# A change to a kernel

A Trainium2 kernel in raw Bass. Each change is traced through the code before it is run; then its result is given, and at the end why.

## The inputs

From the reference program:

~~~python
D_MODEL = 1024
BATCH = 1
SEQ = 256
DEPTH = 2
MIX_WIDTH = D_MODEL
M_HEADS = 4
M_HEAD_DIM = (MIX_WIDTH // 2) // M_HEADS
M_WIDTH = M_HEADS * M_HEAD_DIM
A_HEADS = 8
A_HEAD_DIM = (MIX_WIDTH - M_WIDTH) // A_HEADS
A_WIDTH = A_HEADS * A_HEAD_DIM
D_FF = 4 * D_MODEL
CONV_WIDTH = 5
M_CHUNK = 64
DILATED_PATTERNS = ((128, 1), (512, 4), (2048, 16))
BAND_BLOCK = 64
ROPE_THETA = 10000.0
NORM_EPS = 1e-6
NEG_INF = -1e30
IN_SPLITS = (M_WIDTH, M_WIDTH, M_WIDTH, M_WIDTH, 2 * M_HEADS, 2 * M_HEADS, A_WIDTH, A_WIDTH, A_WIDTH)
IN_WIDTH = 4 * M_WIDTH + 4 * M_HEADS + 3 * A_WIDTH
N_MIXERS = 2
POOL_WINDOWS = (2, 4, 8, 16)
POOL_GROUPS = len(POOL_WINDOWS)
POOL_GROUP_DIM = D_MODEL // POOL_GROUPS
N_HEADS = 16
N_KV_GROUPS = 4
HEADS_PER_GROUP = N_HEADS // N_KV_GROUPS
HEAD_DIM = D_MODEL // N_HEADS
Q_DIM = N_HEADS * HEAD_DIM
KV_DIM = N_KV_GROUPS * HEAD_DIM
N_BRANCHES = 3
IN_PROJ_DIM = Q_DIM + 2 * N_BRANCHES * KV_DIM + N_BRANCHES * N_HEADS
CMP_STRIDE = 16
def setup_inputs(seed=0):
    out = dict(first_inputs(seed))
    for name, value in second_inputs(seed + 1).items():
        if name != "x":
            out[name + "_2"] = value
    return out
def setup_inputs(seed=0):
    import zlib
    import numpy as np
    out = dict(_drawn_inputs(seed))
    spreads = {}
    factors = {'gate_i_b': 8.0,
     'head_norm_g': 3.848,
     'nsa_pe_k_2': 8.0,
     'nsa_w1_k_2': 3.085,
     'nsa_w2_k_2': 3.171,
     'nsa_pe_v_2': 3.909}
    for name, (base, spread) in spreads.items():
        noise = np.random.default_rng([zlib.crc32(name.encode()), seed]).standard_normal(out[name].shape)
        drawn = base * np.exp(spread * noise) if base else spread * noise
        out[name] = __import__('jax').numpy.asarray(drawn.astype(out[name].dtype))
    for name, factor in factors.items():
        out[name] = (out[name] * factor).astype(out[name].dtype)
    return out
~~~

## The kernel

This version passes the check below. Parts that the changes do not touch are left out, as marked.

~~~python
import contextlib
import math
from contextlib import ExitStack
from dataclasses import dataclass
import numpy as np
import concourse.bass as bass
from concourse import mybir
F32 = mybir.dt.float32
F32R = mybir.dt.float32r
I32 = mybir.dt.int32
ALU = mybir.AluOpType
ACT = mybir.ActivationFunctionType
AX = mybir.AxisListType
P = 128
S = 256
D = 1024
KB = D // P
# ... lines 18 to 76 left out
        self.last = (None, 0)
class Signal:
    def __init__(self, sem, order=None):
        self.sem, self.order = sem, order
        self.n, self.count, self.at, self.more, self.key = 0, 0, {}, {}, None
        self.told = {}
        self.begun = self.ended = None
    def up(self, *key, by=1):
        self.count += 1
        key = key or (f"event {self.count}",)
        by += self.more.get(key, 0)
        self.n += by
        self.at[key] = self.n
        self.key = key
        if self.order is not None:
            self.order.last = (self.sem, self.n)
        return self.sem, by
    def of(self, *key):
        if key in self.told:
            other, event = self.told[key]
            return other.sem, other.at.get(event, 0)
        return self.sem, self.at.get(key, 0)
    def tell(self, key, other, *event):
        self.told[key] = other, event
    def mark(self, *key):
        self.at[key] = self.n
# ... lines 103 to 107 left out
        self.begun, self.key = self.n, None
    def second_side(self):
        self.ended, self.n, self.key = (self.n, self.key), self.begun, None
    def join(self):
        n, key = self.ended
# ... lines 113 to 118 left out
    def then_inc(self, sem, by):
        return self
class Counting:
    def one(self, *a, **k):
        return Blank()
    wait_ge = dma_start = matmul = transpose = activation = tensor_tensor = one
# ... lines 125 to 138 left out
    def wait_ge(self, sem, value):
        if value > self.seen.get(sem, 0):
            self.e.wait_ge(sem, value)
            self.seen[sem] = value
# ... lines 143 to 150 left out
        last = [s.order.last if s.order is not None else None for s in self.signals]
# ... lines 152 to 200 left out
class Banks:
    def __init__(self, psum, emptied):
        self.psum, self.emptied = psum, emptied
        self.of = {}
        self.restart()
    def restart(self):
        self.n, self.use = 0, {}
    def hold(self, e, b, *use):
        before = self.use.get(b)
# ... lines 210 to 212 left out
        self.use[b] = use
        self.of[use] = b
        return self.psum[:, b, :]
    def note(self, b, *use):
        self.use[b] = use
    def settle(self, *use):
        self.n, self.use = 0, {b: use for b in range(8)}
    def take(self, e, *use):
        b = self.n % 4
        self.n += 1
        return self.hold(e, b, *use)
    def next(self, e, *use):
        return self.hold(e, self.n % 4, *use)
    def get(self, *use):
        return self.psum[:, self.of[use], :]
# ... lines 228 to 233 left out
    def cols(key, a):
        n = a.shape[1]
        kk = 4 if n > 256 else 8
        for k0 in range(0, KB, kk):
            add((*key, k0 // kk), a[k0 * P:(k0 + kk) * P], kk, n)
# ... lines 239 to 267 left out
    for kind in ("k", "v"):
# ... lines 269 to 281 left out
def build(nc, d, out, tables):
    at, cons_cols, units, place = tables
    dense = len(units) - N_EXP * d["experts"].shape[1]
    with ExitStack() as ctx:
        def sem(name):
            return ctx.enter_context(nc.semaphore(name))
        def sb(name, cols, dt=F32, rows=P):
            return ctx.enter_context(nc.sbuf_tensor(name, [rows, cols], dt))
        psum = ctx.enter_context(nc.psum_tensor("psum", [P, 8, 512], F32))
# ... lines 291 to 298 left out
        HTH = sb("HTH", 8 * S, F32R)[:].rearrange("p (b j s) -> p b j s", b=2, j=4)
        HTL = sb("HTL", 8 * S, F32R)[:].rearrange("p (b j s) -> p b j s", b=2, j=4)
        XA = XT[:].rearrange("p (h k s) -> p h k s", h=2, k=KB)
        XTH, XTL = XA[:, 0], XA[:, 1]
        XP = XT[:].rearrange("p (k s) -> p k s", k=KB)
        XM = XT[:].rearrange("p (k s h) -> p h k s", k=KB, h=2)
# ... lines 305 to 316 left out
        filled, used = Signal(sem("s_filled")), Signal(sem("s_used"))
        a_order, v_order = Order(), Order()
        a_bank, a_done = Signal(sem("s_a_bank"), a_order), Signal(sem("s_a_done"), a_order)
        v_bank, v_done = Signal(sem("s_v_bank"), v_order), Signal(sem("s_v_done"), v_order)
        high, low = Signal(sem("s_high")), Signal(sem("s_low"))
        p_done = Signal(sem("s_p_done"))
        banks = Banks(psum, (a_bank, v_bank))
# ... lines 324 to 329 left out
        ident = C("ident")
# ... lines 331 to 351 left out
        def A(a, n):
            return AR[:, a:a + n]
        def two(r):
            return r.rearrange("p (t n) -> p t n", t=2)
        def tile(t):
            return slice(t * P, t * P + P)
# ... lines 358 to 372 left out
        def hi_lo(u):
            k, n = units[u]
            h = (u % NHL) * UNIT
            return [t[:, h:h + k * n].rearrange("p (k n) -> p k n", k=k) for t in (HI, LO)]
        def split_hi(e, n=1):
            for u in range(e.u, min(e.u + n, len(units))):
                m = units[u][0] * units[u][1]
                h = (u % NHL) * UNIT
                e.wait_ge(*landed(u))
                e.wait_ge(*used.of(u - NHL))
                e.activation(HI[:, h:h + m], slot(u), ACT.Copy).then_inc(*high.up(u))
            e.u += n
        def split_lo(e, n=1):
            for u in range(e.u, min(e.u + n, len(units))):
                m = units[u][0] * units[u][1]
                h = (u % NHL) * UNIT
                e.wait_ge(*high.of(u))
                e.tensor_tensor(LO[:, h:h + m], slot(u), HI[:, h:h + m].bitcast(F32),
                                ALU.subtract).then_inc(*low.up(u))
            e.u += n
        def products(e, out_ap, pairs, start, stop):
            for n, (a, b) in enumerate(pairs):
                ins = e.matmul(out_ap, lhsT=a, rhs=b, start=start and n == 0,
                               stop=stop and n == len(pairs) - 1)
            return ins
        def next_units(e, key, n):
            assert place[key] == e.u, (key, e.u)
            e.u += n
            return range(e.u - n, e.u)
        def col_part(e, use, t, u, i, last, kinds, a, x_ready):
            hv, lv = hi_lo(u)
# ... lines 404 to 407 left out
            if kinds[t] == P:
                xh, xl = [z[:, i * kk:i * kk + kk, a:a + P] for z in
                          ((XTH, XTL) if u < dense else (XM[:, 0], XM[:, 1]))]
                first = [(z[:, k], hv[:, k, :]) for k in range(kk) for z in (xh, xl)]
            else:
                xh = XP[:, i * kk:i * kk + kk, 2 * a:2 * a + P]
                first = [(xh[:, k], hv[:, k, :]) for k in range(kk)]
            e.wait_ge(*high.of(u))
            products(e, bank[:, 0:n], first, i == 0, False)
            e.wait_ge(*low.of(u))
            ins = products(e, bank[:, 0:n], [(xh[:, k], lv[:, k, :]) for k in range(kk)], False, last)
            if t == len(kinds) - 1:
                ins.then_inc(*used.up(u))
# ... lines 421 to 424 left out
        def cols(e, use, key, kinds, x_ready, swap=0, at=None, mid=None):
            nt = len(kinds)
            kk = units[place[(*key, 0)]][0]
            n = KB // kk
            for t in range(nt):
                banks.hold(e, at[t], *use, t) if at else banks.take(e, *use, t)
            for i in range(n):
                u, = next_units(e, (*key, i), 1)
                for t in range(nt):
                    col_part(e, use, t, u, i, i == n - 1, kinds, (t ^ swap) * P, x_ready)
                if mid and i in mid:
                    mid[i]()
        def cols_by_tile(e, use, key, kinds, x_ready, swap=0, at=None, between=None):
            nt = len(kinds)
            n = KB // units[place[(*key, 0)]][0]
            for t in range(nt):
                banks.hold(e, at[t], *use, t) if at else banks.take(e, *use, t)
            us = next_units(e, (*key, 0), n)
            for t in range(nt):
                for i, u in enumerate(us):
# ... lines 445 to 450 stand in the diff
                e.wait_ge(*w)
            e.wait_ge(*high.of(u))
            for nh in range(2):
                products(e, banks.get(*use, t, nh), [
                    (z[:, hb, 2 * i + k, tile(t)], hv[:, k, half(nh)]) for k in range(2)
                    for z in ((HTH, HTL) if kinds[t] == P else (HTH,))], first and i == 0, False)
            e.wait_ge(*low.of(u))
            for nh in range(2):
# ... lines 459 to 461 left out
                if (t, nh) == (len(kinds) - 1, 1):
                    ins.then_inc(*used.up(u))
# ... lines 464 to 467 left out
        def rows(e, use, key, hb, acc, first, stop, kinds, h_ready):
# ... lines 469 to 476 left out
            us = next_units(e, (*key, 0), n)
# ... lines 478 to 485 left out
        def x_ready(name):
            return lambda t, k: [v_bank.of(name, "cols", t, k // 4 * 4)]
        def few(e, use, key, x_ready):
# ... lines 489 to 491 left out
            hv, lv = hi_lo(u)
# ... lines 493 to 495 left out
            e.wait_ge(*high.of(u))
            products(e, bank[0:n, 0:S], [(hv[:, i, :], z[:, i, :]) for i in range(KB)
                                         for z in (XTH, XTL)], True, False)
            e.wait_ge(*low.of(u))
            ins = products(e, bank[0:n, 0:S], [(lv[:, i, :], XTH[:, i, :]) for i in range(KB)],
                           False, True)
            ins.then_inc(*used.up(u))
            filled.tell(use, used, u)
        def few_evict(e, use, key):
# ... lines 505 to 507 left out
            e.activation(TG[0:n, :], banks.get(*use)[0:n, 0:S], ACT.Copy).then_inc(*a_bank.up(*use))
# ... lines 509 to 526 left out
        def turn_rows(e, name, t, src, ready, wait=0, rest=1, b=None):
# ... lines 528 to 537 left out
        def cols_hi(e, name, t):
            for k0 in range(0, KB, 4):
                e.wait_ge(*filled.of(name, "cols", t, k0))
                e.wait_ge(*a_order.last)
                e.activation(XTH[:, k0:k0 + 4, tile(t)],
                             banks.get(name, "cols", t, k0).rearrange("p (k s) -> p k s", k=4),
                             ACT.Copy).then_inc(*a_done.up(name, "cols", t, k0))
        def cols_lo(e, name, t):
            for k0 in range(0, KB, 4):
                e.wait_ge(*a_done.of(name, "cols", t, k0))
                e.wait_ge(*v_order.last)
                e.tensor_tensor(XTL[:, k0:k0 + 4, tile(t)],
                                banks.get(name, "cols", t, k0).rearrange("p (k s) -> p k s", k=4),
                                XTH[:, k0:k0 + 4, tile(t)].bitcast(F32),
                                ALU.subtract).then_inc(*v_bank.up(name, "cols", t, k0))
# ... lines 553 to 695 left out
        def att_turned(e, a, n):
# ... lines 697 to 701 left out
            e.activation(a.PT2[:, n % 2, 0:m], banks.get(a.name, "t", n)[:, 0:m],
                         ACT.Copy).then_inc(*a_bank.up(a.name, "t", n))
# ... lines 704 to 745 left out
        def rope(e, src, dst, nh, cos, sin, tmp, src_at, *use):
# ... lines 747 to 759 left out
            e.tensor_tensor(o1, o1, t[:, :, 32:64], ALU.subtract).then_inc(*v_done.up())
            e.wait_ge(*v_order.last)
            e.tensor_tensor(o2, o2, t[:, :, 0:32], ALU.add).then_inc(*v_done.up("rope", *use))
        def project_out_tensor(e, use, key, y_ready, tile1):
            for nh in range(2):
                cols_by_tile(e, (use, nh), (key, nh), BOTH, y_ready, at=[BA[nh], BA[2 + nh]],
                             between=tile1 if nh == 0 else None)
# ... lines 767 to 779 left out
                *v_bank.up(use, "down", t, nh))
        BOTH = P, P
        GS = A(4096, 2048).rearrange("p (b t n) -> p b t n", b=2, t=2)
        GG, HS = two(A(10752, 1024)), two(A(2048, 512))
# ... lines 784 to 790 stand in the diff
                cols(e, (use, "up", c), (key, "up", c), kinds, ready, swap)
            if gated:
                cols(e, (use, "gate", c), (key, "gate", c), kinds, ready, swap)
        def net_up_scalar(e, use, c, n, kinds, gated):
            hb = c % 2
            for t, kind in enumerate(kinds):
# ... lines 797 to 803 stand in the diff
        def net_gate_scalar(e, use, c, kinds):
            if PACK in kinds:
                t = len(kinds) - 1
                e.wait_ge(*filled.of(use, "gate", c, t))
                e.wait_ge(*a_order.last)
                e.activation(GG[:, c % 2, :], banks.get(use, "gate", c, t),
                             ACT.Copy).then_inc(*a_bank.up(use, "gate", c, t))
        def net_up_vector(e, use, c, n, kinds, gated):
            hb = c % 2
            for t, kind in enumerate(kinds):
# ... lines 814 to 818 left out
                if gated:
                    e.wait_ge(*filled.of(use, "gate", c, t))
                    e.tensor_tensor(g, g, banks.get(use, "gate", c, t)[:, 0:n],
                                    ALU.mult).then_inc(*v_bank.up(use, "gate", c, t))
                else:
# ... lines 824 to 829 stand in the diff
                    e.wait_ge(*a_bank.of(use, "up", c, t))
                    e.wait_ge(*a_bank.of(use, "gate", c, t))
                    for g, src in enumerate((GS[:, hb, t, :], GG[:, hb, :])):
                        for j in range(4):
                            o = (g * 4 + j) * PACK
                            ins = e.matmul(bank[:, o:o + PACK], lhsT=src[:, tile(j)], rhs=C("pairs"),
                                           start=True, stop=True)
                else:
                    e.wait_ge(*(v_bank if gated else v_done).of(use, "gate", c, t))
# ... lines 839 to 846 stand in the diff
                if kind == PACK:
                    e.wait_ge(*a_order.last)
                    e.activation(HS[:, hb, :], bank[:, 0:256], ACT.Silu).then_inc(
                        *a_done.up(use, "silu", c, t))
                else:
                    if c >= 2:
                        e.wait_ge(*filled.of(use, "downed", c - 2))
                    e.wait_ge(*a_order.last)
                    e.activation(HTH[:, hb, 0:nb, tile(t)],
                                 bank[:, 0:n].rearrange("p (j s) -> p j s", j=nb),
                                 ACT.Copy).then_inc(*a_done.up(use, "turn", c, t))
            between()
            if PACK in kinds:
                t = len(kinds) - 1
                e.wait_ge(*v_bank.of(use, "turn", c, t))
                if c >= 2:
                    e.wait_ge(*filled.of(use, "downed", c - 2))
# ... lines 864 to 871 stand in the diff
                    e.wait_ge(*a_done.of(use, "silu", c, t))
                    e.wait_ge(*v_order.last)
                    e.tensor_tensor(HS[:, hb, :], HS[:, hb, :], bank[:, 256:512],
                                    ALU.mult).then_inc(*v_bank.up(use, "turn", c, t))
                else:
                    xh = HTH[:, hb, 0:nb, tile(t)]
                    e.wait_ge(*a_done.of(use, "turn", c, t))
                    e.wait_ge(*v_order.last)
                    e.tensor_tensor(HTL[:, hb, 0:nb, tile(t)],
                                    bank[:, 0:n].rearrange("p (j s) -> p j s", j=nb),
                                    xh.bitcast(F32), ALU.subtract).then_inc(
                        *v_bank.up(use, "turn", c, t))
            between()
            if PACK in kinds:
                t = len(kinds) - 1
                hi, lo = packed_cols(hb, t)
                e.wait_ge(*a_done.of(use, "turn", c, t))
# ... lines 889 to 897 stand in the diff
            rows(e, (use, "down"), (key, "down", c), c % 2, acc, c == 0, c == last, kinds, ready)
            filled.tell((use, "downed", c), used, place[(key, "down", c, 0)] + n - 1)
        def net_tensor(e, use, key, chunks, kinds, gated, acc, ready, swap=0, tile1=None, mid=None):
            n = len(chunks)
            for c in range(n):
                net_up_tensor(e, use, key, c, kinds, gated, ready, swap, tile1)
                if mid and c in mid:
                    mid[c]()
# ... lines 906 to 915 stand in the diff
                n += 1
            return n
        def net_scalar(e, use, key, chunks, kinds, gated, tile1=None, mid=None):
            n, nt = len(chunks), len(kinds)
            if kinds == (PACK,):
                return few_scalar(e, use, key, chunks, mid)
            for c in range(n):
# ... lines 923 to 929 left out
                else:
                    split_hi(e, k)
                    net_up_scalar(e, use, c, chunks[c][1], kinds, gated)
                if gated:
                    split_hi(e, parts_of((key, "gate", c)))
                if mid and c in mid:
                    mid[c]()
                if gated:
                    net_gate_scalar(e, use, c, kinds)
                d = parts_of((key, "down", c - 2)) if c >= 2 else 0
# ... lines 940 to 949 stand in the diff
            n, kinds, early = len(chunks), (PACK,), 0
            for c in range(n):
                split_hi(e, parts_of((key, "up", c)) - early)
                net_up_scalar(e, use, c, chunks[c][1], kinds, True)
                split_hi(e, parts_of((key, "gate", c)))
# ... lines 955 to 969 left out
        def net_vector(e, use, key, chunks, kinds, gated, tile1=None, mid=None):
# ... lines 971 to 973 left out
            for c in range(n):
# ... lines 975 to 981 left out
                if gated:
                    split_lo(e, parts_of((key, "gate", c)))
                net_up_vector(e, use, c, chunks[c][1], kinds, gated)
                if nt == 2 and c == 0 and not gated:
                    split_lo(e, k - 1)
                if mid and c in mid:
                    mid[c]()
                d = parts_of((key, "down", c - 2)) if c >= 2 else 0
# ... lines 990 to 999 stand in the diff
            n, kinds, early = len(chunks), (PACK,), 0
            for c in range(n):
                split_lo(e, parts_of((key, "up", c)) - early)
                split_lo(e, parts_of((key, "gate", c)))
# ... lines 1004 to 1017 left out
        PADW = S + 4
        pad = A(0, 8 * PADW).rearrange("p (b s) -> p b s", b=8)
        kz = A(2080, 2048).rearrange("p (b h s) -> p b h s", b=4, h=2)
        qk = A(2080, 2048).rearrange("p (b s) -> p b s", b=8)
        mv, mo = two(A(4128, 1024)), two(A(5152, 1024))
        aq, ak = two(A(6176, 1024)), two(A(7200, 1024))
        qks = two(A(0, 2048))
        av = two(A(8224, 1024))
        qT = A(9248, 1024).rearrange("p (b s) -> p b s", b=4)
        Y = two(A(10272, 2048))
        W2 = two(A(12320, 2048))
        W4 = A(12320, 2048).rearrange("p (t n) -> p t n", t=4)
        PT2 = two(A(14368, 1024))
# ... lines 1031 to 1049 stand in the diff
            e.wait_ge(s_cons, 16)
            e.wait_ge(*v_done.of("forget", l))
            up, lo, on = C("upper"), C("lower"), C("ones")
            for t, dr, pairs in ((0, 0, [(up, 0)]), (1, 0, [(on, 0), (up, 1)]),
                                 (1, 1, [(lo, 1)]), (0, 1, [(lo, 0), (on, 1)])):
                for n, (m, s) in enumerate(pairs):
# ... lines 1056 to 1130 left out
        def hybrid_tensor(e, l, x_at):
            n1, n2, yn = f"n1.{l}", f"n2.{l}", f"y.{l}"
            xr = x_ready(n1)
            if l == 0:
                idle_first(e, 3)
            turn_rows(e, n1, 0, lambda k: ROWS[:, 0, tile(k)], rows_of(n1, 0), rest=l)
            def second_rows():
                turn_rows(e, n1, 1, lambda k: ROWS[:, 1, tile(k)], rows_of(n1, 1), wait=l, rest=l, b=BA[0])
            if l == 0:
# ... lines 1140 to 1151 stand in the diff
            idle(e, 1)
            scores_tensor(e, l)
            cols(e, ("ak", l), ("ak", l), BOTH, xr, mid={0: lambda: ml_turn_tensor(e, l, 0),
                                                      1: lambda: ml_gather_tensor(e, l, 0)})
            spread_sums_tensor(e, l, 1)
            idle(e, 1)
            cols(e, ("av", l), ("av", l), BOTH, xr, mid={0: lambda: ml_turn_tensor(e, l, 1),
# ... lines 1159 to 1169 left out
            def y_tile(t):
                ready = v_done.of("scaled", l), v_bank.of(("att", l), "y", 0, t, 0)
                turn_rows(e, yn, t, lambda k: Y[:, t, tile(k)], lambda nh: [ready[nh]], rest=1)
            y_tile(0)
            project_out_tensor(e, ("po", l), f"out{l}", x_ready(yn), lambda: y_tile(1))
            turn_rows(e, n2, 0, lambda k: ROWS[:, 0, tile(k)], rows_of(n2, 0))
            net_tensor(e, f"ff{l}", f"ff{l}", UP_CHUNKS, BOTH, False, BA, x_ready(n2),
                       tile1=lambda: turn_rows(e, n2, 1, lambda k: ROWS[:, 1, tile(k)],
                                               rows_of(n2, 1), wait=1, b=BA[0]))
        def evict(e, use, t, dst, n=512, f=ACT.Copy):
# ... lines 1180 to 1193 stand in the diff
            e.wait_ge(*a_order.last)
            e.activation(q4, q4, ACT.Silu).then_inc(*a_done.up("silu", l, part))
        def forget_scalar(e, l):
            ab, ex, ln = (two(sm(16, "forget", i)) for i in range(3))
# ... lines 1198 to 1223 left out
        def ml_turned(e, l, n):
            k0, k1 = ML_KEYS[n]
            m = 2 * (k1 - k0)
            for hp in range(2):
# ... lines 1228 to 1231 left out
                e.activation(PT2[:, hp, 0:m], banks.get("mt", l, n, hp)[:, 0:m],
                             ACT.Copy).then_inc(*a_bank.up("mt", l, n, hp))
        def hybrid_scalar(e, l, x_at):
# ... lines 1235 to 1243 left out
                rms_squares(e, n1, 1, x_at)
            rms_root(e, n1, 1)
            if l == 0:
                split_hi(e, AHEAD)
# ... lines 1248 to 1266 stand in the diff
            for t in range(2):
                evict(e, ("mo", l), t, mo[:, t, :], f=ACT.Sigmoid)
            split_hi(e, 2)
            silu_scalar(e, l, 1)
# ... lines 1271 to 1282 left out
            for t in range(2):
                e.wait_ge(*filled.of("qT", l, t))
                e.wait_ge(*a_order.last)
                e.activation(qT[:, :, tile(t)],
                             banks.get("qT", l, t).rearrange("p (k s) -> p k s", k=4),
                             ACT.Copy).then_inc(*a_bank.up("qT", l, t))
            ml_turned(e, l, 2)
            for t in range(2):
# ... lines 1291 to 1293 left out
                e.activation(kz[0:64, :, 0, tile(t)],
                             banks.get("kz", l, t).rearrange("p (k s) -> p k s", k=4)[0:64],
                             ACT.Copy).then_inc(*a_bank.up("kz", l, t))
# ... lines 1297 to 1313 left out
        def conv_vector(e, l, part, hf):
            for j in range(part * 4 + hf * 2, part * 4 + hf * 2 + 2):
                e.wait_ge(*a_bank.of("pad", l, part, 1))
# ... lines 1317 to 1320 left out
                for k in range(1, 5):
                    e.wait_ge(*v_order.last)
                    e.scalar_tensor_tensor(
                        qk[:, j, :], pad[:, j, k:k + S], cw[:, l, j, k:k + 1], qk[:, j, :], ALU.mult,
                        ALU.add).then_inc(*v_done.up("conv", l, part, hf, j, k))
            v_done.mark("conv", l, part, hf)
        def gates_vector(e, l):
# ... lines 1328 to 1347 left out
            e.scalar_tensor_tensor(LF, f, 0.0, ln, ALU.min,
                                   ALU.subtract).then_inc(*v_done.up("forget", l))
        def sums_vector(e, l):
# ... lines 1351 to 1355 left out
            e.tensor_tensor(CC, G[:, :, 0:8], BB, ALU.subtract).then_inc(*v_done.up("cc", l))
# ... lines 1357 to 1360 left out
        def ml_weigh(e, l, n):
# ... lines 1362 to 1379 left out
            e.tensor_tensor(en, nm, BB[:, qt, dr * 4:dr * 4 + 4],
                            ALU.subtract).then_inc(*v_done.up("ml_en", l, n))
# ... lines 1382 to 1455 left out
        def hybrid_vector(e, l, source):
# ... lines 1457 to 1475 left out
            e.memset(pad[:, :, 0:2], 0.0).then_inc(*v_done.up())
            e.wait_ge(*v_order.last)
            e.memset(pad[:, :, PADW - 2:PADW], 0.0).then_inc(*v_done.up("padded", l))
# ... lines 1479 to 1574 left out
        def pool_scalar(e):
# ... lines 1576 to 1579 left out
            for kp in range(2):
                e.wait_ge(*filled.of("px", 1, kp))
                e.wait_ge(*a_order.last)
                e.activation(PX[:, kp * 4:kp * 4 + 4, tile(1)],
                             banks.get("px", 1, kp).rearrange("p (k s) -> p k s", k=4),
                             ACT.Copy).then_inc(*a_bank.up("px", 1, kp))
# ... lines 1586 to 1635 left out
        HID = A(15360, 128)
# ... lines 1637 to 1668 left out
        def compress_tensor(e, kind, hf):
# ... lines 1670 to 1677 left out
            e.wait_ge(*low.of(u))
# ... lines 1679 to 1682 left out
            if hf:
                ins.then_inc(*used.up(u))
                filled.tell(("hid", kind), used, u)
        def compress2_tensor(e, kind):
# ... lines 1687 to 1690 left out
            e.wait_ge(*low.of(u))
            for n in range(2):
                ins = e.matmul(bank[:, 0:64], lhsT=HID, rhs=w2[n], start=n == 0, stop=n == 1)
            ins.then_inc(*used.up(u))
# ... lines 1695 to 1724 left out
        def sparse_tensor(e):
            xr = x_ready("l1")
# ... lines 1727 to 1762 left out
        def blocks_scalar(e, kind):
# ... lines 1764 to 1767 left out
            e.activation(CBH[:, kind, :, 60:62], pe3, ACT.Copy).then_inc(*a_done.up("pe", kind))
            for gp in range(2):
                for hv, _, src in block_views(kind, gp):
                    e.wait_ge(*filled.of("blocks", kind, gp))
                    e.wait_ge(*a_order.last)
                    e.activation(hv, src, ACT.Copy).then_inc(*a_done.up("blocks", kind, gp))
        def block_views(kind, gp):
            pv = banks.get("blocks", kind, gp).rearrange("p (g n r c) -> p g n r c", g=2, n=16, r=8)
            out = []
            for c in range(2):
                ps = slice(64 * c, 64 * c + 64)
                for a in range(2):
                    hv, lv = [z[ps, kind, 8 * a:8 * a + 8, gp * 30:gp * 30 + 30].rearrange(
# ... lines 1781 to 1783 left out
        def sparse_scalar(e):
# ... lines 1785 to 1790 left out
            for t in range(2):
                for kind in range(2):
                    for h in range(2):
                        e.wait_ge(*filled.of("kvc", 2, t))
                        e.wait_ge(*a_order.last)
                        e.activation(
# ... lines 1797 to 1799 left out
                            ACT.Copy).then_inc(*(a_bank.up("kvc", 2, t) if (kind, h) == (1, 1)
                                                 else a_done.up()))
                a_done.tell(("kcd", t), a_bank, "kvc", 2, t)
            for t in range(2):
                for k0 in (0, 4):
                    e.wait_ge(*filled.of("nqT", t, k0))
                    e.wait_ge(*a_order.last)
                    e.activation(NqT[:, k0:k0 + 4, tile(t)],
                                 banks.get("nqT", t, k0).rearrange("p (k s) -> p k s", k=4),
                                 ACT.Copy).then_inc(*a_bank.up("nqT", t, k0))
# ... lines 1810 to 1813 left out
            for kind in range(2):
                for t in range(2):
# ... lines 1816 to 1818 left out
                    e.activation(KZ[kind][0:64, :, 0, tile(t)],
                                 banks.get("KZ", kind, t).rearrange("p (k s) -> p k s", k=4)[0:64],
                                 ACT.Copy).then_inc(*a_bank.up("KZ", kind, t))
# ... lines 1822 to 1827 left out
            def hidden(kind):
                hv = HID.rearrange("p (g n) -> p g n", g=4)[:, :, 0:15]
# ... lines 1830 to 1838 left out
            def turn_c(qt):
                e.wait_ge(*filled.of("tc", qt))
                e.wait_ge(*a_order.last)
                e.activation(PTC[:, qt, 0:512], banks.get("tc", qt), ACT.Copy).then_inc(
# ... lines 1843 to 1852 left out
        def blocks_vector(e, kind):
# ... lines 1854 to 1856 left out
            e.tensor_tensor(CBL[:, kind, :, 60:62], pe3, CBH[:, kind, :, 60:62].bitcast(F32),
                            ALU.subtract).then_inc(*v_done.up())
            for gp in range(2):
                for i, (hv, lv, src) in enumerate(block_views(kind, gp)):
                    e.wait_ge(*a_done.of("blocks", kind, gp))
                    e.wait_ge(*v_order.last)
                    e.tensor_tensor(lv, src, hv.bitcast(F32), ALU.subtract).then_inc(
                        *(v_bank.up("blocks", kind, gp) if i == 3 else v_done.up()))
        def hidden_vector(e, kind):
            pc = sm(1, "pc")
            bank = banks.get("hid", kind)
            hv = HID.rearrange("p (g n) -> p g n", g=4)[:, :, 0:15]
# ... lines 1869 to 1881 left out
        def hidden_silu(e, kind):
            hv = HID.rearrange("p (g n) -> p g n", g=4)[:, :, 0:15]
# ... lines 1884 to 1909 left out
        def weigh_c_vector(e, qt):
# ... lines 1911 to 1921 left out
            e.tensor_tensor(w3, w3, bc3(mx, 32), ALU.subtract).then_inc(*v_done.up("wc", qt))
# ... lines 1923 to 1956 left out
        def sparse_heads(e, kind, qt):
# ... lines 1958 to 1964 left out
            for hb in range(2):
                y = NTM[:, 0:512] if kind else NY[:, qt, half(hb)]
                e.wait_ge(*v_order.last)
                e.tensor_tensor(
                    y.rearrange("p (h c) -> p h c", h=8),
                    banks.get("nsa", "y", kind, qt, hb).rearrange("p (h c) -> p h c", h=8),
                    bc3(L[:, hb * 8:hb * 8 + 8], 64), ALU.mult).then_inc(
                    *v_bank.up("nsa", "y", kind, qt, hb))
                if kind:
                    e.wait_ge(*v_order.last)
                    e.tensor_tensor(NY[:, qt, half(hb)], NY[:, qt, half(hb)], y,
                                    ALU.add).then_inc(*v_done.up("ny", qt, hb))
# ... lines 1977 to 2109 left out
        def fetched_hi(e, name, t, w):
            for k0 in range(0, KB, 4):
# ... lines 2112 to 2114 left out
                e.activation(XM[:, 0, k0:k0 + 4, t * P:t * P + w], bank[:, :, 0:w],
                             ACT.Copy).then_inc(*a_done.up(name, "cols", t, k0))
        def fetched_lo(e, name, t, w):
            for k0 in range(0, KB, 4):
                bank = banks.get(name, "cols", t, k0).rearrange("p (k s) -> p k s", k=4)
                xh, xl = (XM[:, i, k0:k0 + 4, t * P:t * P + w] for i in range(2))
                e.wait_ge(*a_done.of(name, "cols", t, k0))
                e.wait_ge(*v_order.last)
                e.tensor_tensor(xl, bank[:, :, 0:w], xh.bitcast(F32),
                                ALU.subtract).then_inc(*v_bank.up(name, "cols", t, k0))
# ... lines 2125 to 2172 left out
        def turn_lists_scalar(e, x, side):
# ... lines 2174 to 2176 left out
            e.activation(PB[:, x % 2, 0:nt, :],
                         banks.get("lists", x, side)[:, 0:nt * S].rearrange("p (t n) -> p t n", t=nt),
                         ACT.Copy).then_inc(*a_bank.up("lists", x, side))
        def scatter_scalar(e, x, st, acc, side):
            for nh in range(2):
                e.wait_ge(*expert_done(x))
                e.wait_ge(*a_order.last)
                e.activation(YE[:, st, half(nh)], psum[:, acc[nh], :],
                             ACT.Copy).then_inc(*a_bank.up("ye", x, st, side, nh))
# ... lines 2186 to 2229 left out
        def route_vector(e):
# ... lines 2231 to 2241 left out
            e.tensor_copy(LG, two(banks.get(*turned)[:, 0:16])).then_inc(*v_bank.up(*turned))
# ... lines 2243 to 2258 left out
            e.tensor_tensor(CMB, LG, bc3(mx, 8), ALU.subtract).then_inc(*v_done.up("shifted"))
# ... lines 2260 to 2262 left out
            e.scalar_tensor_tensor(KEY, bank[:, 16:24], 8.0, idx, ALU.mult,
                                   ALU.subtract).then_inc(*v_done.up())
# ... lines 2265 to 2303 left out
        def slots_vector(e, x, side):
            w = WIDTH[0 if side == "first" else side][x]
            for t in range(2):
                e.wait_ge(*v_order.last)
                e.tensor_scalar(PL[:, x % 2, t, 0:w], C("iota")[:, 0:w], AT[:, t, x:x + 1], -1.0,
                                ALU.subtract, ALU.is_equal).then_inc(
# ... lines 2310 to 2508 left out
~~~

## The check

Each version is built for the chip and then run in the instruction-level simulator with its race detector on. The run must end, and the outputs must be finite and agree with the reference within bounds. A version can fail by a data race, a semaphore race, a deadlock, NaN or inf, wrong values, a read of memory that it has not written, or a refusal by the build. The simulator fills memory that was never written with NaN and refuses most reads of bytes that still belong to an earlier tile. The race detector takes semaphore waits and drains, with what follows from them, as order. Queue order serves between TensorE's matmuls and transposes, except in the row-tile case below; on another engine it does not order a compute instruction's write after an earlier compute instruction's read, whatever the distance. It also counts as data races, when nothing orders them, two engines on one PSUM bank and 32-partition quadrant, reads included; two matmuls from different row tiles of one tiling mode into one bank and quadrant; and two Pool instructions in which different Q7 cores both read or both write the same 16 partitions, the cores being counted from each operand's start partition. A wait on an engine's compute instruction covers its earlier compute instructions. Most reads of SBUF or PSUM bytes last written under another tensor's name are refused, padding included.

## Change 1, to the kernel above

~~~diff
--- before.py
+++ after.py
@@ -445,6 +445,35 @@
                     col_part(e, use, t, u, i, i == n - 1, kinds, (t ^ swap) * P, x_ready)
                 if t == 0 and between:
                     between()
+        def across(e, use, key, x_ready):
+            for b in range(2):
+                banks.take(e, *use, b)
+            n = units[place[(*key, 0)]][0]
+            us = next_units(e, (*key, 0), KB // n)
+            for i, u in enumerate(us):
+                hv, lv = hi_lo(u)
+                last = i == len(us) - 1
+                for t in range(2):
+                    for w in x_ready(t, n * (i + 1) - 1):
+                        e.wait_ge(*w)
+                e.wait_ge(*high.of(u))
+                for b in range(2):
+                    for j in range(2):
+                        products(e, banks.get(*use, b)[:, j * S:j * S + S],
+                                 [(hv[:, k, tile(b * 2 + j)], z[:, i * n + k, :]) for k in range(n)
+                                  for z in (XTH, XTL)], i == 0 and j == 0, False)
+                e.wait_ge(*low.of(u))
+                for b in range(2):
+                    for j in range(2):
+                        ins = products(e, banks.get(*use, b)[:, j * S:j * S + S],
+                                       [(lv[:, k, tile(b * 2 + j)], XTH[:, i * n + k, :])
+                                        for k in range(n)], False, last and j == 1)
+                    if b:
+                        ins.then_inc(*used.up(u))
+                        if last:
+                            filled.tell((*use, b), used, u)
+                    elif last:
+                        ins.then_inc(*filled.up(*use, b))
         def row_part(e, use, t, u, i, kb, hb, first, stop, kinds, h_ready):
             hv, lv = hi_lo(u)
             for w in h_ready:
@@ -784,7 +813,11 @@
         def packed_cols(hb, t):
             a = t * P
             return HTH[:, hb, 0:4, a:a + PACK], HTH[:, hb, 0:4, a + PACK:a + P]
+        def still(c, gated):
+            return c >= 1 and not gated
         def net_up_tensor(e, use, key, c, kinds, gated, ready, swap, tile1=None):
+            if still(c, gated):
+                return across(e, (use, "up", c), (key, "up", c), ready)
             if len(kinds) == 2 and c == 0:
                 cols_by_tile(e, (use, "up", c), (key, "up", c), kinds, ready, swap, between=tile1)
             else:
@@ -797,7 +830,10 @@
                 f = ACT.Copy if kind == PACK else ACT.Silu if gated else ACT.Relu
                 e.wait_ge(*filled.of(use, "up", c, t))
                 if c >= 2:
-                    e.wait_ge(*filled.of(use, "turn", c - 2, len(kinds) - 1))
+                    if still(c - 2, gated):
+                        e.wait_ge(*v_done.of(use, "turn", c - 2, t))
+                    else:
+                        e.wait_ge(*filled.of(use, "turn", c - 2, len(kinds) - 1))
                 e.wait_ge(*a_order.last)
                 e.activation(GS[:, hb, t, 0:n], banks.get(use, "up", c, t)[:, 0:n],
                              f).then_inc(*a_bank.up(use, "up", c, t))
@@ -824,6 +860,8 @@
                     e.tensor_tensor(g, g, g, ALU.mult).then_inc(*v_done.up(use, "gate", c, t))
         def net_turn_tensor(e, use, c, n, kinds, gated):
             hb = c % 2
+            if still(c, gated):
+                return
             for t, kind in enumerate(kinds):
                 bank = banks.take(e, use, "turn", c, t)
                 if kind == PACK:
@@ -839,8 +877,18 @@
                     for j in range(n // P):
                         ins = e.transpose(bank[:, tile(j)], GS[:, hb, t, tile(j)], ident)
                 ins.then_inc(*filled.up(use, "turn", c, t))
-        def net_turn_scalar(e, use, c, n, kinds, between):
+        def net_turn_scalar(e, use, c, n, kinds, between, gated=True):
             hb, nb = c % 2, n // P
+            if still(c, gated):
+                for b in range(2):
+                    e.wait_ge(*v_done.of(use, "gate", c, b))
+                    if c >= 2:
+                        e.wait_ge(*filled.of(use, "downed", c - 2))
+                    e.wait_ge(*a_order.last)
+                    e.activation(HTH[:, hb, 2 * b:2 * b + 2, :],
+                                 GS[:, hb, b, :].rearrange("p (j s) -> p j s", j=2),
+                                 ACT.Copy).then_inc(*a_done.up(use, "turn", c, b))
+                return between()
             for t, kind in enumerate(kinds):
                 bank = banks.get(use, "turn", c, t)
                 e.wait_ge(*filled.of(use, "turn", c, t))
@@ -864,8 +912,18 @@
                 e.wait_ge(*a_order.last)
                 e.activation(packed_cols(hb, t)[0], HS[:, hb, :].rearrange("p (j s) -> p j s", j=4),
                              ACT.Copy).then_inc(*a_done.up(use, "turn", c, t))
-        def net_turn_vector(e, use, c, n, kinds, between):
+        def net_turn_vector(e, use, c, n, kinds, between, gated=True):
             hb, nb = c % 2, n // P
+            if still(c, gated):
+                for b in range(2):
+                    xh = HTH[:, hb, 2 * b:2 * b + 2, :]
+                    e.wait_ge(*a_done.of(use, "turn", c, b))
+                    e.wait_ge(*v_order.last)
+                    e.tensor_tensor(HTL[:, hb, 2 * b:2 * b + 2, :],
+                                    GS[:, hb, b, :].rearrange("p (j s) -> p j s", j=2),
+                                    xh.bitcast(F32), ALU.subtract).then_inc(
+                        *v_done.up(use, "turn", c, b))
+                return between()
             for t, kind in enumerate(kinds):
                 bank = banks.get(use, "turn", c, t)
                 if kind == PACK:
@@ -889,9 +947,9 @@
                 e.wait_ge(*v_order.last)
                 e.tensor_tensor(lo, HS[:, hb, :].rearrange("p (j s) -> p j s", j=4), hi.bitcast(F32),
                                 ALU.subtract).then_inc(*v_done.up(use, "low", c, t))
-        def net_down_tensor(e, use, key, c, last, acc, kinds):
-            ready = [(v_bank if kind == P else v_done).of(use, "turn" if kind == P else "low", c, t)
-                     for t, kind in enumerate(kinds)]
+        def net_down_tensor(e, use, key, c, last, acc, kinds, gated):
+            ready = [(v_done if still(c, gated) or kind != P else v_bank).of(
+                use, "turn" if kind == P else "low", c, t) for t, kind in enumerate(kinds)]
             n = 0
             while (key, "down", c, n) in place:
                 n += 1
@@ -906,10 +964,10 @@
                 if c >= 1:
                     net_turn_tensor(e, use, c - 1, chunks[c - 1][1], kinds, gated)
                 if c >= 2:
-                    net_down_tensor(e, use, key, c - 2, n - 1, acc, kinds)
+                    net_down_tensor(e, use, key, c - 2, n - 1, acc, kinds, gated)
             net_turn_tensor(e, use, n - 1, chunks[n - 1][1], kinds, gated)
-            net_down_tensor(e, use, key, n - 2, n - 1, acc, kinds)
-            net_down_tensor(e, use, key, n - 1, n - 1, acc, kinds)
+            net_down_tensor(e, use, key, n - 2, n - 1, acc, kinds, gated)
+            net_down_tensor(e, use, key, n - 1, n - 1, acc, kinds, gated)
         def parts_of(key):
             n = 0
             while (*key, n) in place:
@@ -940,10 +998,11 @@
                 one = min(d, 1) if PACK in kinds else 0
                 if c >= 1:
                     net_turn_scalar(e, use, c - 1, chunks[c - 1][1], kinds,
-                                    lambda: split_hi(e, one))
+                                    lambda: split_hi(e, one), gated)
                 split_hi(e, d - one)
             one = 1 if PACK in kinds else 0
-            net_turn_scalar(e, use, n - 1, chunks[n - 1][1], kinds, lambda: split_hi(e, one))
+            net_turn_scalar(e, use, n - 1, chunks[n - 1][1], kinds, lambda: split_hi(e, one),
+                            gated)
             split_hi(e, parts_of((key, "down", n - 2)) - one)
             split_hi(e, parts_of((key, "down", n - 1)) - (1 if nt == 2 else 0))
         def few_scalar(e, use, key, chunks, mid):
@@ -990,10 +1049,11 @@
                 one = min(d, 1) if PACK in kinds else 0
                 if c >= 1:
                     net_turn_vector(e, use, c - 1, chunks[c - 1][1], kinds,
-                                    lambda: split_lo(e, one))
+                                    lambda: split_lo(e, one), gated)
                 split_lo(e, d - one)
             one = 1 if PACK in kinds else 0
-            net_turn_vector(e, use, n - 1, chunks[n - 1][1], kinds, lambda: split_lo(e, one))
+            net_turn_vector(e, use, n - 1, chunks[n - 1][1], kinds, lambda: split_lo(e, one),
+                            gated)
             split_lo(e, parts_of((key, "down", n - 2)) - one)
             split_lo(e, parts_of((key, "down", n - 1)) - (1 if nt == 2 else 0))
         def few_vector(e, use, key, chunks, mid):
@@ -1031,19 +1091,19 @@
         HM = Y[:, :, 0:512]
         TM = A(15392, 768)
         CT = TM[0:8, 512:768]
-        raw = [two(A(12320, 1024)), two(A(13344, 1024))]
+        raw = two(A(12320, 1024))
         cw = PR("cw").rearrange("p (l b k) -> p l b k", l=2, b=8)
         G, LF, CC, BB = (two(sm(n, "gate", i)) for i, n in enumerate((32, 16, 16, 16)))
         ML = [(dr, qt) for dr in range(2) for qt in range(2)]
         ML_KEYS = ((0, P), (0, S), (0, S), (P, S))
         ML_OUT = [BA[i] for i in (2, 0, 1, 0)]
-        def pad_tensor(e, l, part):
-            for t in range(2):
-                bank = banks.take(e, "pad", l, part, t)
-                e.wait_ge(*a_bank.of("raw", l, part, t))
+        def pad_tensor(e, l):
+            for t in range(2):
+                bank = banks.take(e, "pad", l, t)
+                e.wait_ge(*a_bank.of("raw", l, 0, t))
                 for j in range(4):
-                    ins = e.transpose(bank[:, tile(j)], raw[part][:, t, tile(j)], ident)
-                ins.then_inc(*filled.up("pad", l, part, t))
+                    ins = e.transpose(bank[:, tile(j)], raw[:, t, tile(j)], ident)
+                ins.then_inc(*filled.up("pad", l, t))
         def sums_tensor(e, l):
             bank = banks.take(e, "sums", l)
             ct = bank[:, 0:16].rearrange("p (t g) -> p t g", t=2)
@@ -1140,12 +1200,11 @@
                 idle_first(e, 6)
                 second_rows()
             cols_by_tile(e, ("raw", l, 0), ("qk", l, 0), BOTH, xr, between=second_rows if l else None)
-            cols(e, ("raw", l, 1), ("qk", l, 1), BOTH, xr)
+            across(e, ("raw", l, 1), ("qk", l, 1), xr)
             few(e, ("gates", l), ("gates", l), xr)
-            pad_tensor(e, l, 0)
+            pad_tensor(e, l)
             cols(e, ("mv", l), ("mv", l), BOTH, xr,
                  mid={0: lambda: few_turn(e, ("gates", l), ("gates", l))})
-            pad_tensor(e, l, 1)
             cols(e, ("mo", l), ("mo", l), BOTH, xr, mid={0: lambda: sums_tensor(e, l),
                                                       1: lambda: turn_sums_tensor(e, l)})
             cols(e, ("aq", l), ("aq", l), BOTH, xr, mid={0: lambda: spread_sums_tensor(e, l, 0)})
@@ -1180,14 +1239,23 @@
             e.wait_ge(*filled.of(*use, t))
             e.wait_ge(*a_order.last)
             e.activation(dst, banks.get(*use, t)[:, 0:n], f).then_inc(*a_bank.up(*use, t))
-        def pad_scalar(e, l, part):
-            for t in range(2):
-                e.wait_ge(*filled.of("pad", l, part, t))
+        def pad_scalar(e, l):
+            for t in range(2):
+                e.wait_ge(*filled.of("pad", l, t))
                 e.wait_ge(*v_done.of("padded", l))
                 e.wait_ge(*a_order.last)
-                e.activation(pad[:, part * 4:part * 4 + 4, 2 + t * P:2 + t * P + P],
-                             banks.get("pad", l, part, t).rearrange("p (b s) -> p b s", b=4),
-                             ACT.Copy).then_inc(*a_bank.up("pad", l, part, t))
+                e.activation(pad[:, 0:4, 2 + t * P:2 + t * P + P],
+                             banks.get("pad", l, t).rearrange("p (b s) -> p b s", b=4),
+                             ACT.Copy).then_inc(*a_bank.up("pad", l, 0, t))
+        def pad_across(e, l):
+            for b in range(2):
+                e.wait_ge(*filled.of("raw", l, 1, b))
+                e.wait_ge(*v_done.of("padded", l))
+                e.wait_ge(*a_order.last)
+                e.activation(pad[:, 4 + 2 * b:6 + 2 * b, 2:2 + S],
+                             banks.get("raw", l, 1, b).rearrange("p (b s) -> p b s", b=2),
+                             ACT.Copy).then_inc(*a_bank.up("raw", l, 1, b))
+                a_bank.mark("pad", l, 1, b)
         def silu_scalar(e, l, part):
             q4 = qk[:, part * 4:part * 4 + 4, :]
             e.wait_ge(*v_done.of("conv", l, part, 1))
@@ -1248,19 +1316,17 @@
             cols_hi(e, n1, 1)
             split_hi(e)
             for t in range(2):
-                evict(e, ("raw", l, 0), t, raw[0][:, t, :])
+                evict(e, ("raw", l, 0), t, raw[:, t, :])
             split_hi(e, 3)
-            for t in range(2):
-                evict(e, ("raw", l, 1), t, raw[1][:, t, :])
+            pad_across(e, l)
             split_hi(e)
             few_evict(e, ("gates", l), ("gates", l))
-            pad_scalar(e, l, 0)
+            pad_scalar(e, l)
             split_hi(e)
             forget_scalar(e, l)
             split_hi(e)
             for t in range(2):
                 evict(e, ("mv", l), t, mv[:, t, :])
-            pad_scalar(e, l, 1)
             split_hi(e)
             silu_scalar(e, l, 0)
             split_hi(e)
~~~

### Trace

1. Diff in order.
- `across` is new: two banks by `banks.take`, weights stationary and XTH/XTL moving. Bank b holds output blocks 2b and 2b+1, each 256 columns. It uses `filled`, `used`, `high` and `low`.
- `still(c, gated)`: chunks c >= 1 of an ungated net go through `across`.
- `net_up_scalar`: the wait before rewriting GS changes.
- `net_turn_tensor`: returns early for such chunks. `net_turn_scalar` and `net_turn_vector` copy GS into HTH and HTL without PSUM.
- `net_down_tensor`: `ready` uses `v_done`. Callers pass `gated`.
- `raw` shrinks to one half, at columns 12320 to 13343.
- `pad_tensor` and `pad_scalar` handle only part 0, with bank use `("pad", l, t)`.
- `pad_across` is new: raw part 1 goes from PSUM to pad blocks 4 to 7.
- `hybrid_tensor` and `hybrid_scalar` are reordered to match.

2. `across`, accumulation bits. For i=0, b=0, j=0 the first product has start true. The Trainium skill's PSUM page says this clears the bits of the whole 2 KiB bank on the quadrants written. The first j=1 product has start false, finds clear bits in columns 256 to 511, and overwrites; the later j=1 products add. The j=0 group is never reopened with start, so i=1 adds in both halves.

3. `across`, shapes. A 512-wide key gives `kk = 4`, hence two units. The stationary operand is `hv[:, k, tile(b * 2 + j)]`, 128 columns with indices 0 to 3. The moving operand is `z[:, i * n + k, :]`, 256 columns with `i * n + k` running 0 to 7. The output `[:, j * S:j * S + S]` is 256 fp32 inside one bank. `few` already uses this operand form.

4. `across`, waits. `x_ready(t, 3)` gives `k0` 0 and `x_ready(t, 7)` gives `k0` 4, for both tiles, before the matching matmuls. `used.up(u)` rides on the final b=1 matmul. Matmuls complete in program order, so it covers b=0 too. On the last unit, b=0 raises `filled` and b=1 is told through `used`. Both consumers' keys, `("raw", l, 1, b)` and `(use, "up", c, t)`, exist.

5. Does GS get overwritten early? At c=2, `still(0)` is false, so the old transpose wait stays. At c=3, ACT waits `v_done.of(use, "turn", 1, t)`, raised by the DVE subtract that reads the same GS half. ACT's own read of that half is earlier and is closed by `e.wait_ge(*a_order.last)`. DVE emits turn 1 in iteration 2, so no cycle arises.

6. Turn at c=1: ACT waits `v_done.of(use, "gate", 1, b)`, raised by the squaring of GS. HTH blocks 2b and 2b+1 receive `GS[:, hb, b, :]` split as 2 x 256, which matches the bank layout. At c=3 the wait on `downed` 1 protects hb=1. DVE follows `a_done.of(use, "turn", c, b)`.

7. Could down-projection tile 0 wait only for half b=0? The body of `rows` is left out. Even then, `ready` holds the `v_done` turns of both halves, and `row_part` waits every entry of `h_ready` before its products. HTL is ordered on the printed path.

8. Pad part 1. `pad_across` copies bank b to pad blocks 4+2b and 5+2b, columns 2 to 257, after `filled.of("raw", l, 1, b)` and `padded`. It raises `a_bank.up("raw", l, 1, b)`, equal to the bank's use, then marks `("pad", l, 1, b)` for the convolution. Both keys resolve. The `padded` wait now comes one stage earlier on ACT. The DVE lines before the memset are left out, so a cycle cannot be settled there.

9. Pad part 0 gets the same key check. PE does `bank = banks.take(e, "pad", l, t)`, so the bank's recorded use is `("pad", l, t)`. ACT releases it with `.then_inc(*a_bank.up("pad", l, 0, t))`, a four-part key. The convolution needs that key, `a_bank.of("pad", l, part, 1)`. Nothing marks `("pad", l, t)` on `a_bank`; only `filled` has it.

10. What does the next holder of those banks wait on? `Banks.hold` fetches `before = self.use.get(b)`; its next three lines are left out, but `Banks` is built with `emptied = (a_bank, v_bank)`, and all other printed releases use the bank's own key. `Signal.of` returns `self.at.get(key, 0)`. Value 0 fails `value > self.seen.get(sem, 0)`, so no wait is issued. The renamed key silently drops the release wait.

11. Who takes the banks next? With the pad tiles on slots p and p+1 modulo 4, `mv` takes p+2 and p+3. The mid of `mv` part 0 then runs `few_turn`. Its body is left out, but a take there gets p+4, which is pad tile 0's slot. If it takes none, `mo` tile 0 does.

12. Does another wait cover ACT's read of pad tile 0 before `few_turn` writes? `few_turn` needs TG, evicted by `few_evict`, which stands before `pad_scalar` on ACT, so that wait does not cover the read. `mv` part 0 waits `high` of unit index 5 (qk 4 units, gates 1). Let X be the splits before the raw 0 eviction; PE needs both its units, so X >= 2. After it come 3 and 1 more before `pad_scalar`, making at least 6, so index 5 is split before `pad_scalar`. That `high` wait does not cover the read either.

13. A detour through DVE remains: `low` of index 5 would cover the read only if DVE ran the part 0 convolution, which waits on the pad copy, before that split. Those DVE lines are left out. Nothing printed shows it, and the convolution is a long chain of ops to place ahead of a split that PE needs.

14. Pad tile 1's slot falls to `mo`. Its first unit, index 7, is split after `pad_scalar` if X is at most 3, so that one may be covered by chance. Tile 0 is the exposed one.

15. Raw overlap: `raw` and `pad` keep disjoint columns, and part 0 still waits `a_bank.of("raw", l, 0, t)`, the key that `evict` raises. This closes.

16. Weighing: the arithmetic, layouts and GS/HTH ordering hold. The bank-release key for pad part 0 does not match its use, so a PE write into the bank and ACT's read of it are left unordered on the printed path. Timing would probably keep the values right, but the detector goes by waits. The forecast is a data race on that PSUM bank in the first hybrid layer. The left-out DVE order and the body of `few_turn` are the remaining doubt.

Verdict before the run: it fails with a data race (chance of passing: 18 in 100).

### Result

The version failed with a data race.

~~~text
PsumBankConflict: PSUM bank conflict (core 0): PE WRITE(psum) and the earlier Activation READ(psum) both use PSUM bank 1, partitions 0-31, and nothing orders them: the earlier instruction is Activation instruction #24 and engine PE is only synchronized with Activation instructions through #23.
Prior Instruction I-25222 : ACT Activation wait:S[s_a_bank]>=5 out=[dt.float32@AR_set+2:[[16160, 128], [260, 4], [1, 128]]] in=[dt.float32@psum_set+512:[[4096, 128], [1, 512]], 0, 1, 0] func=ActivationFunctionType.Copy  update:S[s_a_bank]++1
Current Instruction I-2709 :  PE Matmult out=[dt.float32@psum_set+512:[[4096, 128], [1, 16]]] in=[dt.float32@cons_set:[[2762, 16], [1, 16]], dt.float32@TG_set:[[256, 16], [1, 128]]] start_tensor_calc=True stop_tensor_calc=True is_transpose=True tile_size=(32, 128) tile_position=(0, 0) 
~~~

## Trying a fix

Steps 9 to 12 found this fault. Activation #24 is `pad_scalar`'s tile 0 copy from bank 1; PE's matmult on `TG_set` is the gates turn. `PE` is synchronized only through #23. The bank's use needs the key that ACT raises, `("pad", l, 0, t)`.

~~~diff
--- before.py
+++ after.py
@@ -1100,9 +1100,9 @@
         def pad_tensor(e, l):
             for t in range(2):
-                bank = banks.take(e, "pad", l, t)
+                bank = banks.take(e, "pad", l, 0, t)
                 e.wait_ge(*a_bank.of("raw", l, 0, t))
                 for j in range(4):
                     ins = e.transpose(bank[:, tile(j)], raw[:, t, tile(j)], ident)
-                ins.then_inc(*filled.up("pad", l, t))
+                ins.then_inc(*filled.up("pad", l, 0, t))
         def sums_tensor(e, l):
             bank = banks.take(e, "sums", l)
@@ -1242,9 +1242,9 @@
         def pad_scalar(e, l):
             for t in range(2):
-                e.wait_ge(*filled.of("pad", l, t))
+                e.wait_ge(*filled.of("pad", l, 0, t))
                 e.wait_ge(*v_done.of("padded", l))
                 e.wait_ge(*a_order.last)
                 e.activation(pad[:, 0:4, 2 + t * P:2 + t * P + P],
-                             banks.get("pad", l, t).rearrange("p (b s) -> p b s", b=4),
+                             banks.get("pad", l, 0, t).rearrange("p (b s) -> p b s", b=4),
                              ACT.Copy).then_inc(*a_bank.up("pad", l, 0, t))
         def pad_across(e, l):
~~~

The next holder of each pad bank now finds the count that ACT raises, so its write waits for the copy; the convolution's key stays. The added wait makes no likely cycle: ACT's pad copy precedes the splits of later units, and the earlier version had the same wait there. The run stopped in the first layer, so the `across` chunks of the net remain untested; their printed keys agree. A pass is likely. Chance of passing: 80 in 100.

The patched version passed the check.

The run confirms that the race is gone and that the `across` chunks of the net pass with it; the patched version was not run on a chip. The patch cures the fault: take, fill, lookup and release of the pad banks share one key, tile 1 included. It keeps the whole change and gives up only the unordered reuse of those banks. That the matmult is the gates turn, and that `hold` waits on this key, are readings of left-out lines.

## Why change 1 failed

The rule is the message's, and the Trainium skill's PSUM page agrees: two engines on one bank and quadrant must be ordered. Before the change, `pad_tensor` took the bank and `pad_scalar` released it under one key, `("pad", l, part, t)`, so the next holder could find the count.

On a chip an overlap raises `PSUM_COLLISION` and can corrupt the read, and an early transpose could overwrite unread pad data. Not run on a chip.

The trace in hindsight. The forecast was right, by the real cause. Steps 9 and 10 decided it, and step 11 picked pad tile 0 and `few_turn`, which the message bears out.

Step 10 rested on the unseen lines of `hold`, step 11 on the unseen body of `few_turn`, step 13 on unseen DVE order. The result makes the first two likely and closes the third: nothing carried PE past ACT #23. Step 8's doubt about a cycle through `padded` is settled by the patched version, which keeps that wait and passes. Step 14 left tile 1 open, and the run stopped at tile 0; tile 1's key is repaired too. Step 16's "Timing would probably keep the values right" was a guess that no run tested.

To carry over. When a change renames a bank's use, compare the key given to `banks.take` with the key raised on `a_bank` or `v_bank` when it is emptied; where an unknown key answers 0, a mismatch drops the wait without any build error.
